# A change to a kernel

A Trainium2 kernel in Tile. Each change is traced through the code before it is run; then its result is given, and at the end why.

## The inputs

From the reference program:

~~~python
D_MODEL = 1024
BATCH = 1
SEQ = 256
DEPTH = 1
RET_HEADS = 4
RET_DV = D_MODEL // RET_HEADS
RET_DK = RET_DV // 2
RET_CHUNK = 128
SC_WIDTH = D_MODEL
CONV_WIDTH = 3
NSA_DH = 64
NSA_HEADS = D_MODEL // NSA_DH
NSA_KV_HEADS = 4
NSA_HPG = NSA_HEADS // NSA_KV_HEADS
CMP_BLOCK = 32
CMP_STRIDE = 16
CMP_HIDDEN = 256
SLC_BLOCK = 64
N_SELECT = 16
WINDOW = 512
Q_CHUNK = 64
D_FF = ((8 * D_MODEL // 3 + 127) // 128) * 128
N_BRANCH = 3
EPS = 1e-6
NEG = -1e30
FORCE = 1e6
RET_QK_W = RET_HEADS * RET_DK
RET_V_W = RET_HEADS * RET_DV
NSA_Q_W = NSA_HEADS * NSA_DH
NSA_KV_W = NSA_KV_HEADS * NSA_DH
IN_SPLITS = (RET_QK_W, RET_QK_W, RET_V_W, RET_V_W, SC_WIDTH, SC_WIDTH, SC_WIDTH,
             NSA_Q_W, 6 * NSA_KV_W, 3 * NSA_HEADS, N_BRANCH * D_MODEL)
IN_WIDTH = sum(IN_SPLITS)
IN_OFFSETS = tuple(np.cumsum(IN_SPLITS)[:-1].tolist())
kernel_name = 'hybrid_retention_shortconv_nsa_block'
_drawn_inputs = setup_inputs
def setup_inputs(seed: int = 0) -> dict:
    key = jax.random.key(seed)
    ks = jax.random.split(key, 17)
    nrm = jax.random.normal
    f32 = jnp.float32
    return {
        'x': nrm(ks[0], (BATCH, SEQ, D_MODEL), f32),
        'attn_norm_w': 1.0 + 0.02 * nrm(ks[1], (DEPTH, D_MODEL), f32),
        'w_in': nrm(ks[2], (DEPTH, D_MODEL, IN_WIDTH), f32) * D_MODEL ** -0.5,
        'ret_norm_w': 1.0 + 0.02 * nrm(ks[3], (DEPTH, RET_V_W), f32),
        'w_ret_out': nrm(ks[4], (DEPTH, RET_V_W, D_MODEL), f32) * RET_V_W ** -0.5,
        'sc_conv_w': nrm(ks[5], (DEPTH, CONV_WIDTH, SC_WIDTH), f32) * CONV_WIDTH ** -0.5,
        'w_sc_out': nrm(ks[6], (DEPTH, SC_WIDTH, D_MODEL), f32) * SC_WIDTH ** -0.5,
        'nsa_cmp_pos': 0.02 * nrm(ks[7], (DEPTH, 2, CMP_BLOCK, NSA_DH), f32),
        'nsa_cmp_w1': nrm(ks[8], (DEPTH, 2, CMP_BLOCK * NSA_DH, CMP_HIDDEN), f32) * (CMP_BLOCK * NSA_DH) ** -0.5,
        'nsa_cmp_w2': nrm(ks[9], (DEPTH, 2, CMP_HIDDEN, NSA_DH), f32) * CMP_HIDDEN ** -0.5,
        'w_nsa_out': nrm(ks[10], (DEPTH, NSA_Q_W, D_MODEL), f32) * NSA_Q_W ** -0.5,
        'w_mix_out': nrm(ks[11], (DEPTH, D_MODEL, D_MODEL), f32) * D_MODEL ** -0.5,
        'ffn_norm_w': 1.0 + 0.02 * nrm(ks[12], (DEPTH, D_MODEL), f32),
        'w_ffn_up': nrm(ks[13], (DEPTH, D_MODEL, 2 * D_FF), f32) * D_MODEL ** -0.5,
        'ffn_conv_w': nrm(ks[14], (DEPTH, CONV_WIDTH, 2 * D_FF), f32) * CONV_WIDTH ** -0.5,
        'w_ffn_down': nrm(ks[15], (DEPTH, D_FF, D_MODEL), f32) * D_FF ** -0.5,
        'final_norm_w': 1.0 + 0.02 * nrm(ks[16], (D_MODEL,), f32),
    }
def setup_inputs(seed=0):
    import zlib
    import numpy as np
    out = dict(_drawn_inputs(seed))
    spreads = {}
    factors = {'ret_norm_w': 8.0, 'nsa_cmp_pos': 39.574, 'ffn_norm_w': 4.457, 'final_norm_w': 8.161}
    for name, (base, spread) in spreads.items():
        noise = np.random.default_rng([zlib.crc32(name.encode()), seed]).standard_normal(out[name].shape)
        drawn = base * np.exp(spread * noise) if base else spread * noise
        out[name] = __import__('jax').numpy.asarray(drawn.astype(out[name].dtype))
    for name, factor in factors.items():
        out[name] = (out[name] * factor).astype(out[name].dtype)
    return out
~~~

## The kernel

This version passes the check below. Parts that the changes do not touch are left out, as marked.

~~~python
import math
from contextlib import ExitStack
import numpy as np
import concourse.bass as bass
import concourse.tile as tile
from concourse import mybir
from concourse._compat import with_exitstack
from concourse.masks import make_identity
F32 = mybir.dt.float32
F32R = mybir.dt.float32r
AF = mybir.ActivationFunctionType
OP = mybir.AluOpType
AX = mybir.AxisListType
PSUM = bass.MemoryType.PSUM
S = 256
D = 1024
KB = 8
NEG = -1e30
BIG = 3.0e38
EPS = 1e-6
NF = 22
RQ, RK, RV, RG = 0, 512, 1024, 2048
SB, SC, SX, NQ = 3072, 4096, 5120, 6144
KC, VC, KS, VS, KW, VW = 7168, 7424, 7680, 7936, 8192, 8448
NG, MG = 8704, 8752
CV_SC, CV_FC, CV_POS, CV_W2K, CV_W2V = 0, 24, 156, 188, 444
CV_N = 572
CM_Z, CM_T, CM_C0, CM_C1, CM_ANY, CM_BLK, CM_SEL = 0, 128, 384, 400, 416, 418, 422
CM_N = 486
HD = 64
# ... lines 31 to 43 left out
_ORDER = _schedule()
_INDEX = {k: i for i, k in enumerate(_ORDER)}
@with_exitstack
def kernel_body(
# ... lines 48 to 56 left out
    fin: bass.AP,
    cm: bass.AP,
    rc: bass.AP,
    out: bass.AP,
):
    nc = tc.nc
    V, A, T, G = nc.vector, nc.scalar, nc.tensor, nc.gpsimd
    def f32(ap):
        return ap.bitcast(F32)
    def pool(name, **kw):
        return tc.tile_pool(name=name, bufs=1, reuse_waits="tile", **kw)
    keep = ctx.enter_context(pool("keep"))
    wpool = ctx.enter_context(pool("wpool"))
    psum = ctx.enter_context(tc.tile_pool(name="psum", bufs=1, space=PSUM))
    mix_es = ctx.enter_context(ExitStack())
    def bank(tag):
        t = psum.tile([128, 512], F32, tag=tag, name=f"ps_{tag}", bufs=3 if tag == "mm" else 5)
        return t
    ident = keep.tile([128, 128], F32, name="ident")
    cvt = keep.tile([128, CV_N], F32, name="cvt")
    cmt = keep.tile([128, CM_N], F32, name="cmt")
    mhalf = keep.tile([128, 2], F32, name="mhalf")
    rethalf = keep.tile([128, 8], F32, name="rethalf")
    RAWB, SPB = 4, 5
    WARM = 8
    SIDE = 16
    def ring(p, nb, room=0):
        def get(o):
            o = min(o, room)
            return [p.tile([128, 1024 + room], F32R, tag=n, name=n, bufs=nb)[:, o : o + 1024] for n in ("whi", "wlo")]
        return [get] * nb
    splitters, count = ring(wpool, SPB, 4 * SIDE), [0]
    def raw_ring(n):
        return [wpool.tile([128, 1024], F32, tag="raw", name="raw", bufs=RAWB) for _ in range(n)]
    raws, loads = [raw_ring, raw_ring], [0]
    class Item:
        def __init__(self, srcs, consume, pull=0, side=0):
            self.srcs, self.consume, self.pull, self.side = srcs, consume, pull, side
            self.raw, self.parts = [], []
        def load(self):
            for (ap, n), r in zip(self.srcs, raws[loads[0] % len(raws)](len(self.srcs))):
                nc.sync.dma_start(r[:, :n], ap)
                self.raw.append(r)
            loads[0] += 1
        def split(self):
            for (ap, n), r in zip(self.srcs, self.raw):
                hi, lo = splitters[count[0] % len(splitters)](self.side)
                count[0] += 1
                A.copy(hi[:, :n], r[:, :n])
                V.tensor_sub(lo[:, :n], r[:, :n], f32(hi[:, :n]))
                self.parts.append((hi, lo))
    def halves(name, i):
        w = wp[_INDEX[(name, i)]]
        return [(w[:, 0:1024], 1024), (w[:, 1024:2048], 1024)]
    def then(it, f, before=False):
        old = it.consume
        def go(parts):
            if before:
                f()
            old(parts)
            if not before:
                f()
        it.consume = go
        return it
    def piece(name, i, consume, **kw):
        return Item(halves(name, i), consume, **kw)
    def mm(o, l, r, start, stop):
        return T.matmul(o, l, r, start=start, stop=stop, skip_group_check=True)
    def mm3(o, l, r, start, stop):
        (lh, ll), (rh, rl) = l, r
        mm(o, lh, rh, start, False)
        mm(o, lh, rl, False, False)
        mm(o, ll, rh, False, stop)
    pending = []
    def later(f):
        pending.append(f)
    def wait_pieces(n, f):
        later(f if n == 1 else lambda: wait_pieces(n - 1, f))
    def stream(items, gen=None, nxt=(), la=2, ls=1):
        n = len(items)
        items = items + list(nxt)
        for i in range(-la, n):
            if 0 <= i + la < len(items):
                for it in items[max(i, 0) : i + la + 1]:
                    if not it.raw:
                        it.load()
            if 0 <= i + ls < len(items) and not items[i + ls].parts:
                items[i + ls].split()
            if i < 0:
                continue
            due = pending[:]
            pending.clear()
            items[i].consume(items[i].parts)
            for f in due:
                f()
            for _ in range(items[i].pull):
                if gen is not None:
                    next(gen, None)
    WIDE = 288
    def f_consume(act, evac, enter=False):
        def go(parts):
            ah, al = act() if callable(act) else act
            ps = bank("mm")
            for b in range(2):
                hi, lo = parts[b]
                for k in range(KB):
                    c = slice(k * 128, (k + 1) * 128)
                    o = ps[:, b * 256 : (b + 1) * 256]
                    if enter and b == k == 0:
                        mm(ps[:, 0:WIDE], hi[:, c], ah.rearrange("p k t -> p (k t)")[:, 0:WIDE], True, False)
                    else:
                        mm(o, hi[:, c], ah[:, k, :], k == 0, False)
                    mm(o, hi[:, c], al[:, k, :], False, False)
                    mm(o, lo[:, c], ah[:, k, :], False, k == KB - 1)
            evac(ps)
        return go
    def t_pair(name, i0, act, evac, tag="mm", mid=None, **kw):
        st = {}
        def go(half):
            def run(parts):
                ah, al = act() if callable(act) else act
                for t in range(2):
                    if half == 0:
                        st[t] = bank(tag)
                    for q, (hi, lo) in enumerate(parts):
                        for kk in range(2):
                            k = half * 4 + q * 2 + kk
                            c = slice(kk * 512, (kk + 1) * 512)
                            a = slice(t * 128, (t + 1) * 128)
                            mm3(st[t], (ah[:, k, a], al[:, k, a]), (hi[:, c], lo[:, c]), k == 0, k == KB - 1)
                    if half == 1:
                        evac(t, st[t])
                    if half == 1 and t == 0 and mid is not None:
                        mid()
            return run
        return [piece(name, i0, go(0), **kw), piece(name, i0 + 1, go(1), **kw)]
    yp = mix_es.enter_context(pool("yp"))
    def shifted(tag, name, o):
        t = yp.tile([128, KB * S + 4 * SIDE], F32R, tag=tag, name=name)
        return t[:, o : o + KB * S].rearrange("p (k t) -> p k t", k=KB)
    hT = [shifted(n, n, 0) for n in ("hTh", "hTl")]
    M = []
    rstd = yp.tile([128, S], F32, name="rstd")
    ones = yp.tile([128, 128], F32, name="ones")
    x_s = yp.tile([128, HD + KB * S], F32, tag="ysch", name="xT_s")
    xT_s = x_s[:, HD:].rearrange("p (k t) -> p k t", k=KB)
    attn_w = x_s[:, 0:KB]
    xw = [yp.tile([128, KB, S], F32R, tag=n, name=n) for n in ("ynsah", "ynsal")]
    sq = yp.tile([128, KB, S], F32, tag="yscl", name="sq")
    nc.scalar.dma_start(x_s[:, 0 : HD + S], xh)
    V.memset(ones, 1.0)
    V.memset(mhalf, -0.5)
    yp.tile([128, 48], F32, name="line")
    warm = yp.tile([128, 2], F32, name="warm")
    A.activation(warm, mhalf, AF.Exp)
    pw = bank("aux")
    for _ in range(WARM):
        mm(pw[:, 0:128], ones, ones, True, True)
    make_identity(nc, ident)
    def attw(k):
        return attn_w[:, k : k + 1]
    def head_load(k0, k1):
        nc.sync.dma_start(xT_s[:, k0:k1, :], xT[:, k0:k1, :])
    def head_chunk(k0, k1):
        for k in range(k0, k1):
            A.activation(xw[0][:, k, :], xT_s[:, k, :], AF.Copy, scale=attw(k))
            V.scalar_tensor_tensor(
                xw[1][:, k, :], xT_s[:, k, :], attw(k), f32(xw[0][:, k, :]), op0=OP.mult, op1=OP.subtract
            )
    def head_square(c):
        cs = slice(2 * c, 2 * c + 2)
        A.activation(sq[:, cs, :], xT_s[:, cs, :], AF.Square)
        G.tensor_add(sq[:, 2 * c, :], sq[:, 2 * c, :], sq[:, 2 * c + 1, :])
        if c:
            G.tensor_add(sq[:, 0, :], sq[:, 0, :], sq[:, 2 * c, :])
    def row_rstd(ps, rs):
        V.tensor_scalar(rs, ps, 1.0 / D, EPS, op0=OP.mult, op1=OP.add)
        G.tensor_tensor(rs, rs, mhalf, op=OP.pow)
    def spread(rs, tmp, dst):
        pb = bank("aux")
        for t in range(2):
            c = slice(t * 128, (t + 1) * 128)
            V.tensor_scalar(tmp[:, c], ident, rs[:, t : t + 1], None, op0=OP.mult)
            tc.keep_in_program_order(mm(pb[:, c], ones, tmp[:, c], True, True))
        V.tensor_copy(dst, pb[:, 0:S])
    rs0 = yp.tile([128, 2], F32, name="rs0")
    def head_rstd():
        ps = bank("aux")
        for t in range(2):
            tc.keep_in_program_order(
                mm(ps[:, t : t + 1], sq[:, 0, t * 128 : (t + 1) * 128], ones[:, 0:1], True, True)
            )
        row_rstd(ps[:, 0:2], rs0)
    def head_spread():
        spread(rs0, sq[:, 1, :], rstd)
    def head_h(half):
        for c in range(2 * half, 2 * half + 2):
            x2k = xT_s[:, 2 * c : 2 * c + 2, :]
            G.tensor_tensor(x2k, x2k, rstd.unsqueeze(1).to_broadcast([128, 2, S]), op=OP.mult)
            for k in (2 * c, 2 * c + 1):
                A.activation(hT[0][:, k, :], xT_s[:, k, :], AF.Copy, scale=attw(k))
                V.scalar_tensor_tensor(
                    hT[1][:, k, :], xT_s[:, k, :], attw(k), f32(hT[0][:, k, :]), op0=OP.mult, op1=OP.subtract
                )
    att_es = ExitStack()
    at = att_es.enter_context(pool("at"))
    kd = [at.tile([128, 4, 528], F32R, name=n) for n in ("kdh", "kdl")]
    vz = at.tile([128, 2, 2, 4, 128], F32R, name="vz")
    vbd = at.tile([128, 4, 4, 128], F32R, name="vbd")
    sg = at.tile([128, 2, 48], F32, name="sg")
    KCOL = {("ks", 1): 0, ("ks", 0): 128, ("kw", 0): 272, ("kw", 1): 400}
# ... lines 268 to 270 left out
    def w_m(o):
        z = yp.tile([128, 2, 1024 + 4 * SIDE], F32R, tag="m", name="w_m")
        return z[:, 0, o : o + 1024], z[:, 1, o : o + 1024]
    splitters.append(w_m)
    blk = {}
    def cmp_raw_evac(kv):
        def evac(ps):
            p4 = ps.rearrange("p (b t) -> p b t", b=2)
            d = cp.tile([128, 4, S], F32, tag="dd", name="dd", bufs=2)
            dv = d.rearrange("p (b two) t -> p b two t", two=2)
            for par in range(2):
                r = slice(par * 64, par * 64 + 64)
                V.tensor_tensor(dv[0:64, :, par, :], p4[r], rstd[r].unsqueeze(1).to_broadcast([64, 2, S]), op=OP.mult)
            nc.scalar.dma_start(d[64:128, :, 0 : S - 1], d[0:64, :, 1:S])
            wait_pieces(4 if kv else 2, lambda: cmp_blocks(kv, d))
        return evac
    def cmp_blocks(kv, d):
        bb = cp.tile([128, 2048 + 4 * SIDE], F32R, tag="bb", name="bb", bufs=2)[:, 40 : 40 + 2048]
        bb = bb.rearrange("p (l s g c) -> p l s g c", l=16, s=2, g=4)
        G.memset(f32(bb), 0.0)
        pos = cvt[:, CV_POS + 16 * kv : CV_POS + 16 * kv + 16]
        tc.keep_in_program_order(A.copy(bb[:, :, 0, 0, 15], pos))
        tc.keep_in_program_order(V.tensor_sub(bb[:, :, 1, 0, 15], pos, f32(bb[:, :, 0, 0, 15])))
        d5 = d.rearrange("p g (c l two) -> p l g c two", two=2, l=8)
        for i in range(2):
            src = d5[:, :, :, i : i + 15, 0]
            hi, lo = (bb[:, 8 * i : 8 * i + 8, x, :, 0:15] for x in range(2))
            tc.keep_in_program_order(A.copy(hi, src))
            tc.keep_in_program_order(V.tensor_sub(lo, src, f32(hi)))
        blk[kv] = bb.rearrange("p l s g c -> p l (s g c)")
    def key_evac(name):
        def evac(ps):
            p4 = ps.rearrange("p (b t) -> p b t", b=2)
            kv4 = [k.rearrange("p (b two) t -> p b two t", two=2) for k in kd]
            job = []
            for par in range(2):
                r = slice(par * 64, par * 64 + 64)
                for t in range(2):
                    c = KCOL[(name, t)]
                    job.append((p4[r, :, t * 128 : (t + 1) * 128], [k[r, :, par, c : c + 128] for k in kv4]))
            for src, dst in job:
                A.copy(dst[0], src)
            for src, dst in job:
                V.tensor_sub(dst[1], src, f32(dst[0]))
            for par in range(2):
                r = slice(par * 64, par * 64 + 64)
                o = slice(64 - par * 64, 128 - par * 64)
                c = min(KCOL[(name, t)] for t in range(2))
                for k in kv4:
                    nc.gpsimd.dma_start(k[o, :, par, c : c + 256], k[r, :, par, c : c + 256])
        return evac
    hid = {}
    def w1_consume(kv, half):
        def go(parts):
            if half == 0:
                hid[kv] = bank("aux")
            ps = hid[kv][:, 0:256]
            for q, (hi, lo) in enumerate(parts):
                for l in range(4):
                    lp = half * 8 + q * 4 + l
                    c = slice(l * 256, (l + 1) * 256)
                    mm(ps, blk[kv][:, lp, :], hi[:, c], lp == 0, False)
                    mm(ps, blk[kv][:, lp, :], lo[:, c], False, lp == 15)
            if half == 1:
                compress_act(kv, ps)
        return go
    cq = {}
    def compress_tiles():
        lo = yp.tile([128, 2048], F32, tag="ynsal", name="cq_lo")
        hi = yp.tile([128, 2048], F32, tag="ynsah", name="cq_hi")
        for kv in range(2):
            cq["zr", kv] = lo[:, 256 * kv : 256 * kv + 256]
            cq["s1", kv] = lo[0:64, 512 + 256 * kv : 768 + 256 * kv]
            cq["ht", kv] = lo[:, 1024 + 128 * kv : 1152 + 128 * kv].rearrange("p (n c) -> p n c", n=2)
        cq["hr"] = hi[:, 0:1024].rearrange("p (n g o c) -> p n g o c", n=2, g=4, o=8)
        cq["vf"] = hi[:, 1024:2048].rearrange("p (g q d) -> p g q d", g=4, q=4)
    done = set()
    def compress_act(kv, ps):
        if not cq:
            compress_tiles()
        zr = cq["zr", kv]
        A.copy(zr, ps)
        later(lambda: compress_gelu(kv, zr))
    def compress_gelu(kv, zr):
        a = math.sqrt(2.0 / math.pi)
        pz = bank("aux")
# ... lines 357 to 360 left out
        V.tensor_scalar(s1, s1, 0.044715, 1.0, op0=OP.mult, op1=OP.add)
        V.tensor_mul(s1, s1, z)
        A.activation(s1, s1, AF.Tanh, scale=a)
        V.scalar_tensor_tensor(s1, s1, 1.0, z, op0=OP.add, op1=OP.mult)
        if kv == 0:
            later(lambda: later(lambda: compress_out(kv, s1)))
        else:
            later(lambda: compress_out(kv, s1))
    def compress_out(kv, th):
        pt = bank("aux")
        for n in range(2):
# ... lines 372 to 382 left out
    def compress_k(ht):
        pk = bank("aux")
        for n in range(2):
            w = cvt[:, CV_W2K + 128 * n : CV_W2K + 128 * n + 128]
            mm(pk[:, 0:64], w, ht[:, n, :], n == 0, n == 1)
        pkv = pk[:, 0:64].rearrange("p (g c) -> p g c", g=4)
        A.copy(kd[0][:, :, 256:272], pkv)
        V.tensor_sub(kd[1][:, :, 256:272], pkv, f32(kd[0][:, :, 256:272]))
        done.add("k")
# ... lines 392 to 405 left out
    def vv_evac(t, br, ps):
        rs = rs0[:, t : t + 1]
        pv = ps[:, 0:256].rearrange("p (g d) -> p g d", g=4)
        hi, lo = vz[:, t, br, :, 0:64], vz[:, t, br, :, 64:128]
        A.activation(hi, pv, AF.Copy, scale=rs)
        V.scalar_tensor_tensor(lo, pv, rs, f32(hi), op0=OP.mult, op1=OP.subtract)
    def vv_items():
        st = {}
        def go(ks, off):
            def run(parts):
                if ks[0] == 0:
                    st["a"] = [bank("aux"), bank("aux")]
                    st["w"] = bank("aux")
                for k in ks:
                    hi, lo = parts[k - off]
                    for t in range(2):
                        a = slice(t * 128, (t + 1) * 128)
                        l = (xw[0][:, k, a], xw[1][:, k, a])
                        mm3(st["a"][t][:, 0:304], l, (hi[:, 0:304], lo[:, 0:304]), k == 0, k == 7)
                        mm3(
                            st["w"][:, t * 256 : t * 256 + 256],
                            l,
                            (hi[:, 304:560], lo[:, 304:560]),
                            k == 0 and t == 0,
                            k == 7,
                        )
                        if (k, t) == (6, 0):
                            head_rest()
                        if (k, t) == (7, 0):
                            head_spread()
                if ks[-1] == 7:
                    for t in range(2):
                        vv_evac(t, 0, st["a"][t])
                        A.activation(sg[:, t, :], st["a"][t][:, 256:304], AF.Tanh, scale=rsh[:, t : t + 1])
                        V.tensor_scalar(sg[:, t, :], sg[:, t, :], 1.0, 0.5, op0=OP.add, op1=OP.mult)
                    for t in range(2):
                        vv_evac(t, 1, st["w"][:, t * 256 : t * 256 + 256])
                    cg = sg[:, 0, :].rearrange("p (h b) -> p h b", b=3)[:, :, 0:1]
                    V.tensor_scalar(cg, cg, cmt[:, CM_ANY : CM_ANY + 1], None, op0=OP.mult)
            return run
        res = []
        for ks in ([0], [1], [2, 3], [4, 5], [6, 7]):
            res.append(Item([(wv[:, j, :], 560) for j in ks], go(ks, ks[0])))
        return res
    ynsa = []
    aw_es = ExitStack()
    qs_t = {}
    sc_prod = {}
    def q_evac(g):
        def evac(ps):
            p4 = ps.rearrange("p (b t) -> p b t", b=2)
            qs = at.tile([128, 2, 2, S], F32R, tag="qs", name="qs", bufs=2)
            rows = [slice(0, 64), slice(64, 128)]
            for par in range(2):
                r = rows[par]
                A.mul(qs[r, par], p4[r], 0.125)
            for par in range(2):
                r, o = rows[par], rows[1 - par]
                V.scalar_tensor_tensor(qs[o, par], p4[r], 0.125, f32(qs[r, par]), op0=OP.mult, op1=OP.subtract)
            qs_t[g] = qs
        return evac
    def soft_step(u, t, pr):
# ... lines 468 to 471 left out
        p = aw.tile([128, 528 if t else 272], F32, tag=f"P{t}", name=f"P{t}", bufs=4)
        st = aw.tile([128, 3], F32, tag="st", name="st", bufs=6)
        sm = aw.tile([128, 3], F32, tag="sm", name="sm", bufs=6)
# ... lines 475 to 515 left out
    JOBS = [
# ... lines 517 to 520 left out
    def pt_step(u, j):
        pt = bank("aux")
        for br, pr, t, c, dst in JOBS[j]:
            T.transpose(pt[:, dst : dst + 128], u["P"][(t, pr)][:, c : c + 128], ident)
        ph = aw.tile([128, 512], F32R, tag="ph", name="ph", bufs=2)
        pl = aw.tile([128, 512], F32R, tag="pl", name="pl", bufs=2)
        A.copy(ph, pt)
        V.tensor_sub(pl, pt, f32(ph))
        u[j] = (ph, pl)
# ... lines 530 to 544 left out
    def pc_step(u):
        if u["pcT"] is None:
            return
        pt = bank("aux")
        for t in range(2):
            T.transpose(pt[:, t * 128 : (t + 1) * 128], u["pc"][:, t, :], ident)
        ch = u["pcT"]
        A.copy(ch, pt[:, 0:S])
        V.tensor_sub(ch[64:128], pt[64:128, 0:S], f32(ch[64:128]))
    def out_step(u):
        assert "v" in done
        if not ynsa:
            ynsa.extend(yp.tile([128, KB, S], F32R, tag=n, name=n) for n in ("ynsah", "ynsal"))
# ... lines 558 to 561 left out
        low = aw.tile([64, 2, S], F32, tag="low", name="low", bufs=1)
# ... lines 563 to 568 left out
    def attention():
        units = []
        for g in range(4):
            for par in range(2):
                units.append({"g": g, "par": par, "P": {}})
        cur = {}
        for i in range(len(units) + 1):
            u = units[i] if i < len(units) else None
            v = units[i - 1] if i else None
            if u is not None:
                if u["par"] == 0:
                    cur["pc"] = aw.tile([128, 2, 128], F32, tag="pc", name="pc", bufs=2)
                    V.memset(cur["pc"], 0.0)
                    cur["y"] = aw.tile([128, 2, S], F32, tag="y", name="y", bufs=2)
                u["y"] = cur["y"]
                u["pc"] = cur["pc"]
            for k in range(4):
                if u is not None:
                    soft_step(u, k // 2, k % 2)
                if v is not None:
                    if k < 3:
                        pt_step(v, k)
                    if k == 0:
                        v["pcT"] = aw.tile([128, S], F32R, tag="ch", name="ch", bufs=2)
                        pc_step(v)
                    if k:
                        av_step(v, k - 1)
                    if k == 3:
                        out_step(v)
                yield
    def conv3(z, w, o):
        A.activation(o, z, AF.Copy, scale=w[2])
        V.scalar_tensor_tensor(o[:, 1:S], z[:, 0 : S - 1], w[1], o[:, 1:S], op0=OP.mult, op1=OP.add)
        V.scalar_tensor_tensor(o[:, 2:S], z[:, 0 : S - 2], w[0], o[:, 2:S], op0=OP.mult, op1=OP.add)
    def scx_evac(j):
        def evac(ps):
            sx = sc_tmp.tile([128, S], F32, tag="sx", name="sx", bufs=1)
            A.copy(sx, ps[:, S : 2 * S])
            V.tensor_mul(sx, ps[:, 0:S], sx)
            u = sc_tmp.tile([128, S], F32, tag="u", name="u", bufs=4)
            conv3(sx, [cvt[:, CV_SC + 8 * i + j : CV_SC + 8 * i + j + 1] for i in range(3)], u)
            sc_prod[j] = u
        return evac
    def sb_evac(i):
        def evac(ps):
            for b in range(2):
                j = 2 * i + b
                u = sc_prod[j]
                V.tensor_mul(u, ps[:, b * S : (b + 1) * S], u)
                A.copy(ysc[0][:, j, :], u)
                V.tensor_sub(ysc[1][:, j, :], u, f32(ysc[0][:, j, :]))
        return evac
    rsh = at.tile([128, 2], F32, name="rsh")
    def scx(j, **kw):
        return piece("scx", j, f_consume(hT, scx_evac(j), enter=True), side=SIDE, **kw)
    def sbp(j, **kw):
        return piece("sb", j, f_consume(hT, sb_evac(j), enter=True), side=SIDE, **kw)
    def nqp(g, **kw):
        return piece("nq", g, f_consume(hT, q_evac(g), enter=True), side=SIDE, **kw)
    def head_rest():
        head_rstd()
        V.tensor_scalar(rsh, rs0, 0.5, None, op0=OP.mult)
    thg = {}
    def mg_evac(n, c):
        def evac(t, ps):
            th = yp.tile([128, 512], F32, tag="thg", name="thg", bufs=4)
            A.activation(th, ps, AF.Tanh, scale=0.5)
            thg[n, c, t] = th
        return evac
    def o_evac(n, c):
        def evac(t, ps):
            th = thg[n, c, t]
            if not M:
                M.append(yp.tile([128, 2, D], F32, tag="m", name="m"))
            d = M[0][:, t, c * 512 : (c + 1) * 512]
            if n == "o_sc":
                V.scalar_tensor_tensor(d, th, 1.0, ps, op0=OP.add, op1=OP.mult)
                return
            V.scalar_tensor_tensor(th, th, 1.0, ps, op0=OP.add, op1=OP.mult)
            V.tensor_add(d, d, th)
            if n == "o_ret":
                later(lambda: m_out(t, c))
        return evac
    def flip(src, t, c):
        pt = bank("mm")
        for b in range(4):
            T.transpose(pt[:, b * 128 : (b + 1) * 128], src[:, c * 512 + b * 128 : c * 512 + (b + 1) * 128], ident)
        return pt.rearrange("p (b t) -> p b t", b=4)
    def m_out(t, c):
        p3 = flip(M[0][:, t, :], t, c)
        hi, lo = (z[:, 4 * c : 4 * c + 4, t * 128 : (t + 1) * 128] for z in mT)
        A.mul(hi, p3, 0.5)
        V.scalar_tensor_tensor(lo, p3, 0.5, f32(hi), op0=OP.mult, op1=OP.subtract)
    GATE = {"o_ret": 0, "o_sc": 1, "o_nsa": 2}
    YY = {}
    def gate(n, **kw):
        return [p for c in range(2) for p in t_pair("mg", GATE[n] * 4 + 2 * c, hT, mg_evac(n, c), **kw)]
    def proj(n, **kw):
        return [p for c in range(2) for p in t_pair(n, 2 * c, lambda: YY[n], o_evac(n, c), **kw)]
    vv = vv_items()
    g_sc = gate("o_sc")
    items = vv + [
        then(piece("kc", 0, f_consume(xw, cmp_raw_evac(0), enter=True), side=SIDE), lambda: head_h(0), before=True),
        then(piece("vc", 0, f_consume(xw, cmp_raw_evac(1)), side=SIDE), lambda: head_h(1), before=True),
        piece("ks", 0, f_consume(hT, key_evac("ks")), side=SIDE),
        piece("kw", 0, f_consume(hT, key_evac("kw")), side=SIDE),
        g_sc[0],
        g_sc[1],
        piece("w1", 0, w1_consume(0, 0)),
        g_sc[2],
        g_sc[3],
        piece("w1", 1, w1_consume(0, 1)),
        nqp(0),
        nqp(1),
        piece("w1", 2, w1_consume(1, 0)),
        scx(0),
        scx(1),
        piece("w1", 3, w1_consume(1, 1)),
    ]
    vv[0].load()
    head_load(1, 2)
    vv[1].load()
    head_load(2, 4)
    vv[2].load()
    head_load(4, 6)
    head_load(6, 8)
    head_chunk(0, 1)
    vv[0].split()
    head_chunk(1, 2)
    vv[1].split()
    head_chunk(2, 4)
    vv[2].split()
    vv[3].load()
    nc.sync.dma_start(cvt, cv)
    nc.sync.dma_start(cmt, cm)
    for c in range(4):
        if c > 1:
            head_chunk(2 * c, 2 * c + 2)
        head_square(c)
    V.tensor_scalar(rethalf, x_s[:, KB : 2 * KB], 0.5, None, op0=OP.mult)
    att = attention()
    late = []
    plan = "x4 b0 x2 x3 q2 x6 b1 x5 x7 b2 q3 b3 s0 s1 n0 n1 s2 s3 n2 n3".split()
    p_sc, g_nsa = proj("o_sc"), gate("o_nsa")
    made = {"x": scx, "b": sbp, "q": nqp, "s": lambda j: p_sc[j], "n": lambda j: g_nsa[j]}
    for n, e in enumerate(plan):
        late.append(made[e[0]](int(e[1])))
        late[-1].pull = (36 * (n + 1)) // len(plan) - 36 * n // len(plan)
    cut = 9
    stream(items[:cut], nxt=items[cut:])
    def wide(tag):
        def get(n):
            z = yp.tile([128, 2, 1024], F32, tag=tag, name="raw_w")
            return [z[:, 0, :], z[:, 1, :]]
        return get
    raws += [wide("ysch"), wide("yscl")]
    stream(items[cut:-3], nxt=items[-3:], la=4)
    del raws[2:]
    stream(items[-3:], nxt=late[:2])
    ysc = [yp.tile([128, KB, S], F32R, tag=n, name=n) for n in ("ysch", "yscl")]
    YY.update(o_sc=ysc)
    splitters.pop()
    cp_es.close()
    aw = aw_es.enter_context(pool("aw"))
    stream(late, att)
    for _ in att:
        pass
    assert not pending
    YY.update(o_nsa=ynsa)
    aw_es.close()
# ... lines 739 to 741 left out
    yret = [bp.tile([128, KB, S], F32R, tag=n, name=n) for n in ("yreth", "yretl")]
# ... lines 743 to 745 left out
    rct = rp.tile([128, 1536], F32, name="rct")
    nc.scalar.dma_start(rct, rc)
    qk = {n: [rp.tile([128, 4, S], F32R, name=f"{n}{x}") for x in "hl"] for n in ("q", "k")}
    rv = [rp.tile([128, 2, D], F32R, name=f"rv{x}") for x in "hl"]
    gg = {(t, c): rp.tile([128, 512], F32, name=f"gg{t}{c}") for t in range(2) for c in range(2)}
    def rope_evac(n, i):
        def evac(ps):
            p3 = ps.rearrange("p (h t) -> p h t", h=2)
            C = rct[:, 0:S].unsqueeze(1)
            Sn = rct[:, S : 2 * S].unsqueeze(1)
            t1 = rp.tile([128, 2, S], F32, tag="t1", name="t1", bufs=2)
            t2 = rp.tile([128, 2, S], F32, tag="t2", name="t2", bufs=1)
            V.tensor_tensor(t1, p3, C.to_broadcast([128, 2, S]), op=OP.mult)
            for a in range(2):
                o, r = slice(64 * a, 64 * a + 64), slice(64 - 64 * a, 128 - 64 * a)
                V.tensor_tensor(t2[o], p3[r], Sn[o].to_broadcast([64, 2, S]), op=OP.mult)
            V.tensor_add(t1, t1, t2)
            hi, lo = (z[:, 2 * i : 2 * i + 2, :] for z in qk[n])
            A.copy(hi, t1)
            V.tensor_sub(lo, t1, f32(hi))
        return evac
    def rv_evac(c):
        def evac(t, ps):
            hi, lo = (z[:, t, c * 512 : (c + 1) * 512] for z in rv)
            A.copy(hi, ps)
            V.tensor_sub(lo, ps, f32(hi))
        return evac
    def rg_evac(c):
        def evac(t, ps):
            g = gg[(t, c)]
            A.activation(g, ps, AF.Tanh, scale=0.5)
            V.scalar_tensor_tensor(g, g, 1.0, ps, op0=OP.add, op1=OP.mult)
        return evac
    def ret_scores(u):
        h = u["h"]
        (qh, ql), (kh, kl) = [[z[:, h, :] for z in qk[n]] for n in ("q", "k")]
        ps = bank("aux")
# ... lines 783 to 787 left out
        s = rp.tile([128, 384], F32, tag="s", name="s", bufs=1)
        sh = rp.tile([128, 384], F32R, tag="sh", name="sh", bufs=2)
        sl = rp.tile([128, 384], F32R, tag="sl", name="sl", bufs=2)
# ... lines 791 to 796 left out
    def ret_values(u):
# ... lines 798 to 806 left out
        bs = rp.tile([128, 2, 6], F32, tag="bs", name="bs", bufs=2)
        mv = rp.tile([128, 2, 2], F32, tag="mv", name="mv", bufs=2)
        rs = rp.tile([128, 2], F32, tag="rs2", name="rs2", bufs=2)
# ... lines 810 to 833 left out
    def retention():
        us = [{"h": h} for h in range(4)]
        for i in range(6):
            if i < 4:
                ret_scores(us[i])
            if 1 <= i < 5:
                ret_values(us[i - 1])
            if i >= 2:
                ret_out(us[i - 2])
            yield
    items = [piece("r" + n, i, f_consume(hT, rope_evac(n, i), enter=(n, i) == ("q", 0)), side=SIDE) for n in "qk" for i in range(2)]
# ... lines 845 to 852 left out
    for _ in ret:
# ... lines 854 to 858 left out
    mT = [yp.tile([128, KB, S], F32R, tag=n, name="mT") for n in ("ysch", "yscl")]
    x2T = mp.tile([128, KB, S], F32, name="x2T")
    mp.tile([128, 32], F32, name="line")
    x2w = [yp.tile([128, KB, S], F32R, tag=n, name="x2w") for n in ("ynsah", "ynsal")]
    x2, hn, ffb = [], [], []
    ssq = {}
    def half_stat(t, c, dump):
        cc = slice(c * 512, c * 512 + 512)
        q = mp.tile([128, 2], F32, tag=f"ssq{c}", name="ssq", bufs=2)
        A.activation(dump, x2[t][:, cc], AF.Square, accum_out=q[:, 0:1])
        if c == 0:
            V.tensor_scalar(q[:, 1:2], q[:, 0:1], 1.0 / D, EPS, op0=OP.mult, op1=OP.add)
            ssq[t] = q
        else:
            V.scalar_tensor_tensor(q[:, 1:2], q[:, 0:1], 1.0 / D, ssq[t][:, 1:2], op0=OP.mult, op1=OP.add)
            rs = mp.tile([128, 1], F32, tag="rs", name="rs", bufs=2)
            G.tensor_tensor(rs, q[:, 1:2], mhalf[:, 0:1], op=OP.pow)
            ssq[t] = rs
    def token_room():
        x2b = bp.tile([128, 2, D], F32, tag="yreth", name="x2b")
        hnb = bp.tile([128, 2, D], F32, tag="yretl", name="hnb")
        x2.extend(x2b[:, t, :] for t in range(2))
        hn.extend(hnb[:, t, :] for t in range(2))
        nc.scalar.dma_start(x2b, xt)
    def norm_row():
        ffb.append(yp.tile([128, D], F32, tag="m", name="ffb"))
        nc.scalar.dma_start(ffb[0], ffw.to_broadcast([128, D]))
    def mix_evac(c):
        def evac(t, ps):
            cc = slice(c * 512, (c + 1) * 512)
            V.tensor_add(x2[t][:, cc], ps, x2[t][:, cc])
            V.tensor_mul(hn[t][:, cc], x2[t][:, cc], ffb[0][:, cc])
            half_stat(t, c, ps)
            if (c, t) == (1, 1):
                x2_out(0, 1)
                later(lambda: x2_out(1, 1))
        return evac
    def x2_out(t, c):
        p3 = flip(hn[t], t, c)
        hi, lo, keep_ = (z[:, 4 * c : 4 * c + 4, t * 128 : (t + 1) * 128] for z in (*x2w, x2T))
        A.copy(hi, p3)
        V.tensor_sub(lo, p3, f32(hi))
        A.copy(keep_, p3)
    def x2_first():
        for t in range(2):
            x2_out(t, 0)
    def mix_sums():
        for t in range(2):
            V.tensor_copy(rs0[:, t : t + 1], ssq[t])
        spread(rs0, ones_tmp, rstd)
    items = []
# ... lines 910 to 918 left out
    ones_tmp = fp.tile([128, 2, S], F32, tag="hf", name="hf", bufs=1).rearrange("p b t -> p (b t)")
    finb = fp.tile([128, D], F32, name="finb")
    nc.scalar.dma_start(finb, fin.to_broadcast([128, D]))
    NX = 4
    def ffn_h():
        h2.extend(shifted(n, "h2", 0) for n in ("hTh", "hTl"))
        for c in range(4):
            hf = fp.tile([128, 2, S], F32, tag="hf", name="hf", bufs=1)
            ks = slice(2 * c, 2 * c + 2)
            V.tensor_tensor(hf, x2T[:, ks, :], rstd.unsqueeze(1).to_broadcast([128, 2, S]), op=OP.mult)
            A.copy(h2[0][:, ks, :], hf)
            V.tensor_sub(h2[1][:, ks, :], hf, f32(h2[0][:, ks, :]))
    acts = {}
    def up_evac(j):
        def evac(ps):
            if j == 0:
                mix_sums()
            if j % 2 == 0:
                acts[j // 2] = [fp.tile([128, 2, S], F32R, tag=f"act{x}", name=f"act{x}", bufs=3) for x in "hl"]
            u = fp.tile([128, 2, S], F32, tag="uu", name="uu", bufs=3)
            if j < NX:
                z = fp.tile([128, 2, S], F32, tag="zz", name="zz", bufs=1)
                zf = z.rearrange("p b t -> p (b t)")
                V.tensor_tensor(z, ps.rearrange("p (b t) -> p b t", b=2), rstd.unsqueeze(1).to_broadcast([128, 2, S]), op=OP.mult)
                ps = zf
            for b in range(2):
                ch = j + NF * b
                conv3(
                    ps[:, b * S : (b + 1) * S],
                    [cvt[:, CV_FC + 44 * i + ch : CV_FC + 44 * i + ch + 1] for i in range(3)],
                    u[:, b, :],
                )
            A.activation(u[:, 0, :], u[:, 0, :], AF.Silu)
            V.tensor_mul(u[:, 0, :], u[:, 0, :], u[:, 1, :])
            hi, lo = (z[:, j % 2, :] for z in acts[j // 2])
            A.copy(hi, u[:, 0, :])
            V.tensor_sub(lo, u[:, 0, :], f32(hi))
# ... lines 956 to 958 left out
        def go(parts):
            ah, al = acts[i]
            last = i == NF // 2 - 1
            for t in range(2):
                a = slice(t * 128, (t + 1) * 128)
                for c in range(2):
                    if i == 0:
                        pd[(t, c)] = bank("aux")
                    split = i >= SPLIT and (t, c) == (1, 1)
                    if i == SPLIT and split:
                        pd["end"] = bank("aux")
                    for c0, c1 in [(0, 256), (256, 512)] if split else [(0, 512)]:
                        w = slice(c * 512 + c0, c * 512 + c1)
                        o = pd["end"][:, 0:256] if c0 else pd[(t, c)][:, 0:c1]
                        for kk, (hi, lo) in enumerate(parts):
                            start = kk == 0 and i == (SPLIT if c0 else 0)
                            mm3(o, (ah[:, kk, a], al[:, kk, a]), (hi[:, w], lo[:, w]), start, last and kk == 1)
                        if last:
                            row_done(t, w, o)
        return go
    def add_x2(t):
        for c in range(2 - t):
            ps = pd[(t, c)]
            V.tensor_add(ps, ps, x2[t][:, c * 512 : c * 512 + 512])
    def add_end():
        a, b, ps = x2[1][:, 512:768], x2[1][:, 768:1024], pd[(1, 1)]
        V.tensor_add(ps[:, 0:256], ps[:, 0:256], a)
        V.tensor_add(b, ps[:, 256:512], b)
        V.tensor_add(pd["end"][:, 0:256], pd["end"][:, 0:256], b)
    acc = {}
    pin = tc.keep_in_program_order
    def row_done(t, w, o):
        q = mp.tile([128, 2], F32, tag=f"q{w.start}", name="q", bufs=2)
# ... lines 992 to 999 left out
        if w.stop == D:
            rs = mp.tile([128, 1], F32, tag="rs", name="rs", bufs=2)
# ... lines 1002 to 1005 left out
            if t == 1:
# ... lines 1007 to 1009 left out
                scale(V, 1, slice(320, 640))
    def scale(e, t, w):
        if e is V:
            pin(V.tensor_scalar(hn[t][:, w], x2[t][:, w], ssq[t], None, op0=OP.mult))
            nc.sync.dma_start(out[:, t, w], hn[t][:, w])
        else:
            pin(A.activation(hn[t][:, w], x2[t][:, w], AF.Copy, scale=ssq[t]))
            nc.scalar.dma_start(out[:, t, w], hn[t][:, w])
    early = {}
    def up_early(j):
        def part(j, k0):
            parts, ps = early[j]
            for k in range(k0, k0 + 4):
                for b in range(2):
                    hi, lo = parts[b]
                    c = slice(k * 128, (k + 1) * 128)
                    o = ps[:, b * S : (b + 1) * S]
                    mm3(o, (hi[:, c], lo[:, c]), (x2w[0][:, k, :], x2w[1][:, k, :]), k == 0 and b == 0, k == KB - 1)
        def go(parts):
            early[j] = (parts, bank("mm"))
            if j == 0:
                mm(early[j][1][:, 0:16], parts[0][0][:, 0:128], x2w[0][:, 0, 0:16], True, True)
            part(j, 0)
            if j == 1:
                for i in range(2):
                    part(i, 4)
                    up_evac(i)(early[i][1])
# ... lines 1037 to 1052 left out
def _consts():
    p = np.arange(128)
    cm = np.zeros((128, CM_N), np.float32)
# ... lines 1056 to 1069 left out
    ang = (pos[None, :] * np.tile(theta, 2).astype(np.float32)[:, None]).astype(np.float32)
# ... lines 1071 to 1077 left out
def _pack(w):
    w_in = w["w_in"][0]
    def fm(src, *cols):
        b = np.stack([src[:, c : c + 128].reshape(KB, 128, 128) for c in cols])
        return b.transpose(2, 0, 1, 3).reshape(128, 2048)
    def tm(src, col, half):
        return src[half * 512 : half * 512 + 512, col : col + 512].reshape(4, 128, 512).transpose(1, 0, 2).reshape(128, 2048)
    single = {"kc": KC, "vc": VC, "ks": KS, "kw": KW}
# ... lines 1086 to 1088 left out
    w1 = w["nsa_cmp_w1"][0].reshape(2, 2, 8, 128, 256)
# ... lines 1090 to 1111 left out
    def pk(v):
        return v.reshape(-1, 128).T
# ... lines 1114 to 1117 left out
    cv = np.concatenate(
        [
            pk(w["sc_conv_w"][0]),
            pk(w["ffn_conv_w"][0]),
            pos,
            w2k,
# ... lines 1124 to 1129 left out
    cm, rc = _consts()
# ... lines 1131 to 1134 left out
def kernel(**inputs):
# ... lines 1136 to 1141 left out
    for name, a in _pack({k: np.asarray(v) for k, v in inputs.items()}).items():
        a = np.ascontiguousarray(a)
        arrays[f"in_{name}_dram"] = a
        args.append(nc.dram_tensor(f"in_{name}_dram", a.shape, _mybir.dt.from_np(a.dtype), kind="ExternalInput").ap())
    args.append(nc.dram_tensor("out_0_dram", (128, 2, D), F32, kind="ExternalOutput").ap())
# ... lines 1147 to 1152 left out
~~~

## The check

Each version is built for the chip and then run in the instruction-level simulator with its race detector on. The run must end, and the outputs must be finite and agree with the reference within bounds. A version can fail by a data race, a semaphore race, a deadlock, NaN or inf, wrong values, a read of memory that it has not written, or a refusal by the build. The simulator fills memory that was never written with NaN and refuses most reads of bytes that still belong to an earlier tile. Tile gives a tile its slot at its first write; tiles of one tag take their slots in the order in which the code first writes them, while other ready work may be reordered; a deadlock over slots is found when the kernel is built.

## Change 1, to the kernel above

~~~diff
--- before.py
+++ after.py
@@ -78,7 +78,7 @@
     mhalf = keep.tile([128, 2], F32, name="mhalf")
     rethalf = keep.tile([128, 8], F32, name="rethalf")
     RAWB, SPB = 4, 5
-    WARM = 8
+    WARM = 10
     SIDE = 16
     def ring(p, nb, room=0):
         def get(o):
@@ -89,20 +89,26 @@
     def raw_ring(n):
         return [wpool.tile([128, 1024], F32, tag="raw", name="raw", bufs=RAWB) for _ in range(n)]
     raws, loads = [raw_ring, raw_ring], [0]
+    exact = [False]
+    def in_order(ins):
+        if exact[0]:
+            tc.keep_in_program_order(ins)
     class Item:
         def __init__(self, srcs, consume, pull=0, side=0):
             self.srcs, self.consume, self.pull, self.side = srcs, consume, pull, side
+            self.room = None
             self.raw, self.parts = [], []
         def load(self):
-            for (ap, n), r in zip(self.srcs, raws[loads[0] % len(raws)](len(self.srcs))):
+            room = self.room or raws[loads[0] % len(raws)]
+            for (ap, n), r in zip(self.srcs, room(len(self.srcs))):
                 nc.sync.dma_start(r[:, :n], ap)
                 self.raw.append(r)
             loads[0] += 1
-        def split(self):
+        def split(self, cast=A.copy):
             for (ap, n), r in zip(self.srcs, self.raw):
                 hi, lo = splitters[count[0] % len(splitters)](self.side)
                 count[0] += 1
-                A.copy(hi[:, :n], r[:, :n])
+                in_order(cast(hi[:, :n], r[:, :n]))
                 V.tensor_sub(lo[:, :n], r[:, :n], f32(hi[:, :n]))
                 self.parts.append((hi, lo))
     def halves(name, i):
@@ -219,13 +225,13 @@
         nc.sync.dma_start(xT_s[:, k0:k1, :], xT[:, k0:k1, :])
     def head_chunk(k0, k1):
         for k in range(k0, k1):
-            A.activation(xw[0][:, k, :], xT_s[:, k, :], AF.Copy, scale=attw(k))
+            in_order(A.activation(xw[0][:, k, :], xT_s[:, k, :], AF.Copy, scale=attw(k)))
             V.scalar_tensor_tensor(
                 xw[1][:, k, :], xT_s[:, k, :], attw(k), f32(xw[0][:, k, :]), op0=OP.mult, op1=OP.subtract
             )
     def head_square(c):
         cs = slice(2 * c, 2 * c + 2)
-        A.activation(sq[:, cs, :], xT_s[:, cs, :], AF.Square)
+        in_order(A.activation(sq[:, cs, :], xT_s[:, cs, :], AF.Square))
         G.tensor_add(sq[:, 2 * c, :], sq[:, 2 * c, :], sq[:, 2 * c + 1, :])
         if c:
             G.tensor_add(sq[:, 0, :], sq[:, 0, :], sq[:, 2 * c, :])
@@ -249,8 +255,8 @@
         row_rstd(ps[:, 0:2], rs0)
     def head_spread():
         spread(rs0, sq[:, 1, :], rstd)
-    def head_h(half):
-        for c in range(2 * half, 2 * half + 2):
+    def head_h(c):
+        if True:
             x2k = xT_s[:, 2 * c : 2 * c + 2, :]
             G.tensor_tensor(x2k, x2k, rstd.unsqueeze(1).to_broadcast([128, 2, S]), op=OP.mult)
             for k in (2 * c, 2 * c + 1):
@@ -260,7 +266,12 @@
                 )
     att_es = ExitStack()
     at = att_es.enter_context(pool("at"))
-    kd = [at.tile([128, 4, 528], F32R, name=n) for n in ("kdh", "kdl")]
+    kd = []
+    def key_room(tag):
+        z = at.tile([128, 2, 1056], F32, tag=tag, name="raw_k")
+        return lambda n: [z[:, i, 0:1024] for i in range(n)]
+    def query_room(n):
+        return [at.tile([128, 1024], F32, tag="qs", name="raw_q", bufs=2) for _ in range(n)]
     vz = at.tile([128, 2, 2, 4, 128], F32R, name="vz")
     vbd = at.tile([128, 4, 4, 128], F32R, name="vbd")
     sg = at.tile([128, 2, 48], F32, name="sg")
@@ -300,6 +311,8 @@
         blk[kv] = bb.rearrange("p l s g c -> p l (s g c)")
     def key_evac(name):
         def evac(ps):
+            if not kd:
+                kd.extend(at.tile([128, 4, 528], F32R, tag=n, name=n) for n in ("kdh", "kdl"))
             p4 = ps.rearrange("p (b t) -> p b t", b=2)
             kv4 = [k.rearrange("p (b two) t -> p b two t", two=2) for k in kd]
             job = []
@@ -429,24 +442,24 @@
                             k == 0 and t == 0,
                             k == 7,
                         )
-                        if (k, t) == (6, 0):
-                            head_rest()
-                        if (k, t) == (7, 0):
-                            head_spread()
                 if ks[-1] == 7:
+                    head_rest()
+                    items[6].split()
                     for t in range(2):
+                        A.activation(sg[:, t, :], st["a"][t][:, 256:304], AF.Tanh, scale=rsh[:, t : t + 1])
                         vv_evac(t, 0, st["a"][t])
-                        A.activation(sg[:, t, :], st["a"][t][:, 256:304], AF.Tanh, scale=rsh[:, t : t + 1])
-                        V.tensor_scalar(sg[:, t, :], sg[:, t, :], 1.0, 0.5, op0=OP.add, op1=OP.mult)
                     for t in range(2):
                         vv_evac(t, 1, st["w"][:, t * 256 : t * 256 + 256])
-                    cg = sg[:, 0, :].rearrange("p (h b) -> p h b", b=3)[:, :, 0:1]
-                    V.tensor_scalar(cg, cg, cmt[:, CM_ANY : CM_ANY + 1], None, op0=OP.mult)
             return run
         res = []
         for ks in ([0], [1], [2, 3], [4, 5], [6, 7]):
             res.append(Item([(wv[:, j, :], 560) for j in ks], go(ks, ks[0])))
         return res
+    def nsa_gates():
+        for t in range(2):
+            A.activation(sg[:, t, :], sg[:, t, :], AF.Copy, scale=0.5, bias=0.5)
+        cg = sg[:, 0, :].rearrange("p (h b) -> p h b", b=3)[:, :, 0:1]
+        A.activation(cg, cg, AF.Copy, scale=cmt[:, CM_ANY : CM_ANY + 1])
     ynsa = []
     aw_es = ExitStack()
     qs_t = {}
@@ -629,10 +642,10 @@
         head_rstd()
         V.tensor_scalar(rsh, rs0, 0.5, None, op0=OP.mult)
     thg = {}
-    def mg_evac(n, c):
+    def mg_evac(n, c, early):
         def evac(t, ps):
             th = yp.tile([128, 512], F32, tag="thg", name="thg", bufs=4)
-            A.activation(th, ps, AF.Tanh, scale=0.5)
+            A.activation(th, ps, AF.Tanh, scale=rsh[:, t : t + 1] if early else 0.5)
             thg[n, c, t] = th
         return evac
     def o_evac(n, c):
@@ -661,22 +674,20 @@
         V.scalar_tensor_tensor(lo, p3, 0.5, f32(hi), op0=OP.mult, op1=OP.subtract)
     GATE = {"o_ret": 0, "o_sc": 1, "o_nsa": 2}
     YY = {}
-    def gate(n, **kw):
-        return [p for c in range(2) for p in t_pair("mg", GATE[n] * 4 + 2 * c, hT, mg_evac(n, c), **kw)]
+    def gate(n, early=False, **kw):
+        act = xw if early else hT
+        return [p for c in range(2) for p in t_pair("mg", GATE[n] * 4 + 2 * c, act, mg_evac(n, c, early), **kw)]
     def proj(n, **kw):
         return [p for c in range(2) for p in t_pair(n, 2 * c, lambda: YY[n], o_evac(n, c), **kw)]
     vv = vv_items()
-    g_sc = gate("o_sc")
+    g_sc = gate("o_sc", early=True)
     items = vv + [
-        then(piece("kc", 0, f_consume(xw, cmp_raw_evac(0), enter=True), side=SIDE), lambda: head_h(0), before=True),
-        then(piece("vc", 0, f_consume(xw, cmp_raw_evac(1)), side=SIDE), lambda: head_h(1), before=True),
-        piece("ks", 0, f_consume(hT, key_evac("ks")), side=SIDE),
+        then(piece("kc", 0, f_consume(xw, cmp_raw_evac(0), enter=True), side=SIDE), head_spread),
+        piece("vc", 0, f_consume(xw, cmp_raw_evac(1), enter=True), side=SIDE),
+        *[then(g_sc[c], lambda c=c: head_h(c), before=True) for c in range(4)],
+        piece("w1", 0, w1_consume(0, 0)),
+        piece("ks", 0, f_consume(hT, key_evac("ks"), enter=True), side=SIDE),
         piece("kw", 0, f_consume(hT, key_evac("kw")), side=SIDE),
-        g_sc[0],
-        g_sc[1],
-        piece("w1", 0, w1_consume(0, 0)),
-        g_sc[2],
-        g_sc[3],
         piece("w1", 1, w1_consume(0, 1)),
         nqp(0),
         nqp(1),
@@ -685,27 +696,37 @@
         scx(1),
         piece("w1", 3, w1_consume(1, 1)),
     ]
+    kc, vc = items[5:7]
+    vv[3].room, vv[4].room, vc.room = key_room("kdh"), key_room("kdl"), query_room
     vv[0].load()
     head_load(1, 2)
     vv[1].load()
     head_load(2, 4)
     vv[2].load()
     head_load(4, 6)
+    vv[3].load()
     head_load(6, 8)
+    vv[4].load()
+    kc.load()
+    vc.load()
+    nc.sync.dma_start(cmt, cm)
+    nc.sync.dma_start(cvt, cv)
+    exact[0] = True
     head_chunk(0, 1)
-    vv[0].split()
+    vv[0].split(V.tensor_copy)
     head_chunk(1, 2)
     vv[1].split()
     head_chunk(2, 4)
     vv[2].split()
-    vv[3].load()
-    nc.sync.dma_start(cvt, cv)
-    nc.sync.dma_start(cmt, cm)
+    head_chunk(4, 6)
+    vv[3].split()
+    head_chunk(6, 8)
+    vv[4].split()
     for c in range(4):
-        if c > 1:
-            head_chunk(2 * c, 2 * c + 2)
         head_square(c)
-    V.tensor_scalar(rethalf, x_s[:, KB : 2 * KB], 0.5, None, op0=OP.mult)
+    exact[0] = False
+    then(vc, lambda: V.tensor_scalar(rethalf, x_s[:, KB : 2 * KB], 0.5, None, op0=OP.mult))
+    then(vc, nsa_gates)
     att = attention()
     late = []
     plan = "x4 b0 x2 x3 q2 x6 b1 x5 x7 b2 q3 b3 s0 s1 n0 n1 s2 s3 n2 n3".split()
@@ -714,7 +735,7 @@
     for n, e in enumerate(plan):
         late.append(made[e[0]](int(e[1])))
         late[-1].pull = (36 * (n + 1)) // len(plan) - 36 * n // len(plan)
-    cut = 9
+    cut = 11
     stream(items[:cut], nxt=items[cut:])
     def wide(tag):
         def get(n):
~~~

### Trace

1. Hunks, in order.
- `WARM` 8 to 10: two more warm matmuls into bank `pw`.
- `exact`/`in_order`, `Item.room`, `split(cast)`: optional pinning, another raw source, another engine for the hi copy.
- `head_chunk`/`head_square`: their A instructions may be pinned.
- `head_h(c)`: one two-slab chunk per call instead of two.
- `kd` becomes a late list; `key_room` uses tags `kdh`/`kdl`, `query_room` tag `qs`; `key_evac` makes the real `kd`.
- `vv_items`: `head_rest` moves after the last matmuls, `head_spread` leaves, `items[6].split()` enters; the gate arithmetic moves to `nsa_gates` on A.
- `mg_evac`/`gate`: an `early` form reading `xw` and scaling by `rsh`.
- `items`: new order, with `head_spread` attached to `kc`.
- Prologue: all five `vv` items, `kc` and `vc` loaded up front, all `vv` split up front; `rethalf` and `nsa_gates` hang on `vc`; `cut` is 11.

2. Item numbers: `vv` 0 to 4, `kc` 5, `vc` 6, `g_sc` 7 to 10, `w1` 0 at 11, `ks` 12, `kw` 13, `w1` 1 at 14, `nq` 15 and 16, `w1` 2 at 17, `scx` 18 and 19, `w1` 3 at 20. So `items[6]` is `vc`, and `items` is the kernel's list when `go` runs in the first `stream`. `cut = 11` ends after `g_sc[3]`, which carries `head_h(3)`, the last user of `xT_s`; `wide("ysch")` is used only after that.

3. Raw slots. `vv[0]`, `vv[1]`, `vv[2]` take 1+1+2 = 4 slots of `raw`, which has 4. `vv[3]` and `vv[4]` go to `raw_k`: 2*1056*4 = 8448 bytes, and `kd` is 4*528*4 = 8448, so no growth. `kc` needs two `raw` slots, those of `vv[0]` and `vv[1]`; does its DMA, written before their splits, block them? The splits need only the earlier loads and `xT_s`, whose loads precede `kc.load()` on sync. A slot is given at first write, so the DMA waits while the splits run. `vc` uses two `qs` slots of 4096 bytes, the size of the later `qs` tile. No cycle.

4. Split slots. Six splitters: five ring entries, then `w_m`. Counts: `vv[0]` 0, `vv[1]` 1, `vv[2]` 2 and 3, `vv[3]` 4 and 5 (`w_m`), `vv[4]` 6 and 7. Counts 6 and 7 are the sixth and seventh `whi` tiles, so they wait for the matmuls of `vv[0]` and `vv[1]`, traced later in `stream`. Do the pinned A copies lock those out? The matmuls need `xw[..][:, 0]` and `xw[..][:, 1]` and the first two splits, all earlier on A and V, and the aux banks: `pw` plus three of five. They wait on nothing behind count 6. `kc` takes counts 8 and 9 (slots of `vv[2]`), `vc` takes 10 and 11 (slot of `vv[3]`, and `w_m` after `vv[3]`). All of those consumers are traced before the `vc` split. This closes.

5. `V.tensor_copy` for `vv[0]` reads F32 SBUF and writes an F32R SBUF tile, followed on V by the subtraction that reads it; V may access both. Tile supplies the semaphore the Trainium skill requires for a same-engine read after write on VectorE.

6. Early gates. `h` equals `x*w*rstd`, and `xw` holds `x*w` in halves. `t_pair` puts tokens on partitions (`ah[:, k, a]` is the left operand), so `rsh[:, t:t+1]`, which is `0.5*rs0`, is the correct per-partition scale. `rsh` is written in `head_rest` at item 4, before items 8 and 10. `xw` is needed until item 10; `compress_tiles` retakes `ynsah`/`ynsal` only at item 14. Values agree.

7. `nsa_gates`: `Copy` with scale 0.5 and bias 0.5 gives 0.5*tanh+0.5, equal to the old add and multiply. Immediates for scale and bias, and a `[128,1]` scale, are forms that the Trainium skill's ScalarE page lists. `cmt` has its DMA traced before. The readers of `sg` come with attention, after item 6 (in left-out lines of `soft_step`).

8. `vc` and `ks` with `enter=True`: the first matmul writes 288 columns; columns 256 to 287 spill into the b=1 half. At b=1, k=0 a `start=True` matmul clears the bank's bits and overwrites, after b=0 is complete, so the spill vanishes. The reads reach into slab k=1, already written.

9. `head_rest` at item 4: `head_rstd` reads `sq[:, 0]`, written by the squares and G adds in the prologue. `rs0` is then ready for `vv_evac`. Good.

10. `rstd` is the moved value. Its only writer in this phase is `V.tensor_copy(dst, pb[:, 0:S])` inside `spread(rs0, sq[:, 1, :], rstd)`, reached from `head_spread`. Formerly `head_spread` ran at `(k, t) == (7, 0)` in the last `vv` item, before `kc`. Where is it now? `then(piece("kc", 0, f_consume(xw, cmp_raw_evac(0), enter=True), side=SIDE), head_spread)`, with no `before=True`. In `then`, `before=False` gives `old(parts)` first and `f()` after.

11. What does `old(parts)` do? `f_consume.go` ends with `evac(ps)`, called at once. `cmp_raw_evac(0)` issues `V.tensor_tensor(dv[0:64, :, par, :], p4[r], rstd[r].unsqueeze(1)...)` immediately; only `cmp_blocks` is deferred by `wait_pieces`. Could a `pending` entry have called `head_spread` earlier? `later` receives only `cmp_blocks`, `compress_*`, `m_out` and `x2_out`, and the `vv` consumers no longer call `head_spread`. So item 5 reads `rstd` on partitions 0 to 63 and 64 to 127 before any instruction that writes it.

12. Can Tile's reordering mend this? Dependencies follow program order: the read comes first, so the later `tensor_copy` is a write after a read and must follow it. `rstd` is a tile of its own in `yp`, and no earlier statement writes that name. The read therefore meets bytes that nothing wrote, on every schedule. Had it run on, NaN would enter `d`, `bb` and the compressed keys. For `vc`, `head_h` and the rest, `rstd` is written in time.

13. Ranking: the early loads and pinned splits close in steps 3 and 4, and the gate algebra in steps 6 and 7. The certain fault is the `rstd` read in `kc`'s evacuation, met at item 5. The expected failure is a read of never-written memory, with NaN as its consequence if the read itself were let through.

Verdict before the run: it reads memory that it has not written, or goes out of bounds (chance of passing: 3 in 100).

### Result

The version read memory that it had not written, or went out of bounds.

~~~text
RuntimeError: Attempt to read data for sbuf tensor rstd_74 (id: 13) accessed memory that's uninitialized
~~~

## Trying a fix

Steps 10 to 12 found this fault: `rstd_74` in the message is the `rstd` tile that `cmp_raw_evac(0)` reads before `then` calls `head_spread`. The repair must write it before that read; writing it between the matmuls of `kc` and that read keeps the spread deferred past them.

~~~diff
--- before.py
+++ after.py
@@ -683,5 +683,5 @@
     g_sc = gate("o_sc", early=True)
     items = vv + [
-        then(piece("kc", 0, f_consume(xw, cmp_raw_evac(0), enter=True), side=SIDE), head_spread),
+        piece("kc", 0, f_consume(xw, lambda ps: (head_spread(), cmp_raw_evac(0)(ps)), enter=True), side=SIDE),
         piece("vc", 0, f_consume(xw, cmp_raw_evac(1), enter=True), side=SIDE),
         *[then(g_sc[c], lambda c=c: head_h(c), before=True) for c in range(4)],
~~~

The tuple evaluates `head_spread()` first, so the copy into `rstd` precedes both evacuation reads and every `head_h`. Its aux bank is the sixth of five slots and reuses `pw`, finished long before; the bank `ps` of `kc` is separate and stays live. What remains is a second fault hidden behind the first, in the pinned prologue, the borrowed `kdh`, `kdl` and `qs` slots, or left-out lines. The traced slot waits close, so passing is likely. Chance of passing: 85 in 100.

The patched version passed the check.

The run confirms that with `head_spread()` placed between `kc`'s matmuls and its evacuation, the refused read of `rstd` is gone; it was not run on a chip. The patch cures the fault and adds no more order than the data need. It gives up only tracing the spread behind `kc`'s evacuation; the early loads, pinned splits and early gates stay. Adding `before=True` to the old `then` was another place to mend, ahead of `kc`'s matmuls.

## Why change 1 failed

The deciding rule is that a tile's first read must come after its write in the written order, because Tile keeps a write behind a read written earlier. The refusal of the unwritten read comes from the check's text and its message; that the later write cannot move ahead of the read comes from Tile's tracking of a write after a read. Before the change, the spread in the last `vv` item protected these lines.

A chip would be harmed as well (not run): by the code, `kc`'s evacuation multiplies by whatever bytes SBUF held, so the compressed keys are wrong.

The trace in hindsight. Steps 10 and 11 decided it, and both hold. The placement of `head_spread` in the removed lines agrees with step 10, and the call of `evac(ps)` at the end of `f_consume`'s `go` agrees with step 11.

Recounted, step 2's indices, step 3's 8448 bytes and step 4's twelve counts stand. One detail of step 3 is inexact: not all loads of `xT_s` are on sync, since slab 0 comes by `nc.scalar.dma_start(x_s[:, 0 : HD + S], xh)`. That load is still written before `kc.load()` and does not depend on it, so the conclusion is unchanged.

The first run settles the read before write. The pass of the patched version leaves the early loads, pinned splits and early gates standing in the simulator. Step 7 rested partly on left-out lines for the readers of `sg`.

To carry over. When a change moves a producer such as `head_spread` into a callback of another item, check whether the callback runs before or after that item's own evacuation, and whether that evacuation reads the produced tile at once or in a deferred call.
